# A change to a kernel

A Trainium2 kernel in Tile. Each change is traced through the code before it is run; then its result is given, and at the end why.

## The inputs

From the reference program:

~~~python
D_MODEL = 1024
BATCH = 1
SEQ = 1024
DEPTH = 1
HEAD_DIM = 64
BLOCK = 128
A_Q_HEADS = 16
A_KV_HEADS = 2
A_GROUP = A_Q_HEADS // A_KV_HEADS
A_WINDOW = 128
B_PATTERNS = ((128, 1), (512, 4), (2048, 16))
B_HEADS_PER_GROUP = 8
B_HEADS = B_HEADS_PER_GROUP * len(B_PATTERNS)
A_Q_W = A_Q_HEADS * HEAD_DIM
A_KV_W = A_KV_HEADS * HEAD_DIM
B_W = B_HEADS * HEAD_DIM
B_OUT_W = B_HEADS_PER_GROUP * HEAD_DIM
IN_W = A_Q_W + 2 * A_KV_W + 3 * B_W + 2 * D_MODEL
D_FF = -(-8 * D_MODEL // (3 * 256)) * 256
ROPE_THETA = 10000.0
LN_EPS = 1e-5
DEEPNORM_ALPHA = (2 * DEPTH) ** 0.25
DEEPNORM_BETA = (8 * DEPTH) ** -0.25
NEG_INF = -1e30
kernel_name = "hybrid_swa_sink_dilated_gated_deepnorm_adaln"
_drawn_inputs = setup_inputs
def setup_inputs(seed: int = 0) -> dict:
    key = jax.random.key(seed)
    ks = jax.random.split(key, 20)
    f32 = jnp.float32
    nrm = lambda k, shape, scale: jax.random.normal(k, shape, f32) * scale
    x = jax.random.normal(ks[0], (BATCH, SEQ, D_MODEL), f32)
    c = jax.random.normal(ks[1], (BATCH, D_MODEL), f32)
    offset = jax.random.randint(ks[2], (BATCH, 1), 0, 1024, dtype=jnp.int32)
    positions = offset + jnp.arange(SEQ, dtype=jnp.int32)[None, :]
    return {
        "x": x,
        "c": c,
        "positions": positions,
        "w_ada": nrm(ks[3], (DEPTH, D_MODEL, 6 * D_MODEL), 0.1 * D_MODEL ** -0.5),
        "b_ada": nrm(ks[4], (DEPTH, 6 * D_MODEL), 0.01),
        "w_in": nrm(ks[5], (DEPTH, D_MODEL, IN_W), D_MODEL ** -0.5),
        "sinks": nrm(ks[6], (DEPTH, A_Q_HEADS), 1.0),
        "w_branch_a": nrm(ks[7], (DEPTH, A_Q_W, D_MODEL), A_Q_W ** -0.5),
        "w_branch_b": nrm(ks[8], (DEPTH, B_OUT_W, D_MODEL), B_OUT_W ** -0.5),
        "w_o": nrm(ks[9], (DEPTH, D_MODEL, D_MODEL), DEEPNORM_BETA * D_MODEL ** -0.5),
        "ln1_g": 1.0 + nrm(ks[10], (DEPTH, D_MODEL), 0.02),
        "ln1_b": nrm(ks[11], (DEPTH, D_MODEL), 0.02),
        "w_gate_up": nrm(ks[12], (DEPTH, D_MODEL, 2 * D_FF), D_MODEL ** -0.5),
        "w_down": nrm(ks[13], (DEPTH, D_FF, D_MODEL), DEEPNORM_BETA * D_FF ** -0.5),
        "ln2_g": 1.0 + nrm(ks[14], (DEPTH, D_MODEL), 0.02),
        "ln2_b": nrm(ks[15], (DEPTH, D_MODEL), 0.02),
    }
def setup_inputs(seed=0):
    import zlib
    import numpy as np
    out = dict(_drawn_inputs(seed))
    spreads = {}
    factors = {'b_ada': 7.675,
     'sinks': 8.0,
     'ln1_g': 2.804,
     'ln1_b': 2.72,
     'ln2_g': 2.873,
     'ln2_b': 2.865}
    for name, (base, spread) in spreads.items():
        noise = np.random.default_rng([zlib.crc32(name.encode()), seed]).standard_normal(out[name].shape)
        drawn = base * np.exp(spread * noise) if base else spread * noise
        out[name] = __import__('jax').numpy.asarray(drawn.astype(out[name].dtype))
    for name, factor in factors.items():
        out[name] = (out[name] * factor).astype(out[name].dtype)
    return out
~~~

## The kernel

This version passes the check below. Parts that the changes do not touch are left out, as marked.

~~~python
import math
from contextlib import ExitStack
import numpy as np
import concourse.bass as bass
import concourse.tile as tile
from concourse import mybir
from concourse._compat import with_exitstack
F32 = mybir.dt.float32
F32R = mybir.dt.float32r
I32 = mybir.dt.int32
AF = mybir.ActivationFunctionType
OP = mybir.AluOpType
PSUM = bass.MemoryType.PSUM
DRAM = bass.MemoryType.DRAM
P = 128
T = 1024
D = 1024
KC = D // P
HD = 64
NB = T // P
TH = T // 2
A_PAIRS = 8
B_PAIRS = 4
B_DIL = (1, 4, 16)
D_FF = 2816
NF = D_FF // P
# ... lines 27 to 34 left out
class Weights:
# ... lines 36 to 39 left out
    def add(self, src, kh, scale=None, dest=None):
        self.jobs.append((src, kh, scale, dest))
    def send(self):
        while self.sent < min(len(self.jobs) if self.limit is None else self.limit, len(self.done) + self.ahead):
# ... lines 44 to 52 left out
    def step(self):
# ... lines 54 to 58 left out
        _, kh, _, dest = self.jobs[i]
        raw = self.raws.pop(i)
        if dest is None:
            hi, lo = [self.pool.tile([P, 512], F32R, name=s, tag=s, bufs=4) for s in ("w_hi", "w_lo")]
        else:
            hi, lo = dest()
        self.nc.scalar.activation(hi, raw, AF.Copy)
        self.nc.vector.tensor_tensor(lo, raw, hi, op=OP.subtract)
        self.done.append((hi, lo, kh))
        self.send()
    def prepare(self, pieces):
        while len(self.done) < min(self.used + pieces, len(self.jobs)):
# ... lines 71 to 80 left out
class Pairs:
    def __init__(self, nc, pool, wpool, source):
        self.nc, self.pool, self.wpool, self.source = nc, pool, wpool, source
        self.raws, self.sums, self.first, self.ready = {}, {}, {}, []
# ... lines 85 to 88 left out
    def first_load(self, p):
        self.first[p] = []
        for h in (H0, H1):
            raw = self.wpool.tile([P, TH], F32, name="w_raw", tag="w_raw", bufs=3)
            self.nc.sync.dma_start(raw, self.source(p, 0)[:, h])
            self.first[p].append(raw)
    def add(self, p, step, own=None):
# ... lines 96 to 100 left out
        elif step == 1:
            tt(self.sums[p][1], self.sums[p][0], r1[:, H0], op=OP.subtract)
        elif step == 2:
# ... lines 104 to 106 left out
    def weights(self, p, i):
        if self.first.get(p):
            return self.first[p].pop(0)
# ... lines 110 to 112 left out
    def split(self, p, i):
        hi, lo = [self.wpool.tile([P, 512], F32R, name=s, tag=s, bufs=4) for s in ("w_hi", "w_lo")]
        src = self.weights(p, i)
        self.nc.scalar.activation(hi, src, AF.Copy)
        self.nc.vector.tensor_tensor(lo, src, hi, op=OP.subtract)
        self.ready.append((hi, lo))
@with_exitstack
def decoder_layer(ctx: ExitStack, tc: tile.TileContext, I, out, dbg=None):
# ... lines 121 to 123 left out
    wpool = ctx.enter_context(tc.tile_pool(name="wpool", bufs=2))
    bigu = ctx.enter_context(tc.tile_pool(name="bigu", bufs=8))
# ... lines 126 to 134 left out
    def split(hi, lo, src):
        nc.scalar.activation(hi, src, AF.Copy)
        nc.vector.tensor_tensor(lo, src, hi, op=OP.subtract)
# ... lines 138 to 142 left out
    def wide(name, pool, parts=((0, 0), (0, 1), (1, 0), (1, 1))):
        ts = {(s, t, k): pool.tile([P, 4, TH], F32R, name=f"{name}{s}{t}{k}", tag="big")
              for t, k in parts for s in range(2)}
        return (lambda s, t, k: ts[s, t, k // 4][:, k % 4]), ts
    u, u_t = wide("u", bigu, ((1, 0), (0, 0), (0, 1), (1, 1)))
# ... lines 148 to 150 left out
    def mac(ps, w, m, first, last):
        nc.tensor.matmul(ps, w[0], m[0], start=first, stop=False)
        nc.tensor.matmul(ps, w[0], m[1], start=False, stop=False)
        nc.tensor.matmul(ps, w[1], m[0], start=False, stop=last)
    ws = Weights(nc, wpool)
    EARLY = 3
    early_gate_dc, lead_gate_dc = 3, 6
    def add_chunk(src, pieces, kh, scale=None, dest=None):
        for i in range(pieces):
            ws.add(src[:, i * 512:(i + 1) * 512], kh, scale, dest)
# ... lines 161 to 169 left out
    for x, _ in gate_pairs[:EARLY_PAIRS]:
# ... lines 171 to 174 left out
    late, pools = {}, {"bigu": bigu}
    def pair_dest(store, key, pool, name):
        def dest():
            if key not in store:
                store[key] = [pools[pool(key)].tile([P, 2, D], F32R, name=name, tag="big"), 0]
            hl, c = store[key]
            store[key][1] += 1
            return hl[:, 0, c * 512:(c + 1) * 512], hl[:, 1, c * 512:(c + 1) * 512]
        return dest
    for eh in range(2):
        for kp in range(4):
            add_chunk(I["w_o"][eh, kp], 2, 1, lambda eh=eh: gates[2][:, eh * 512:(eh + 1) * 512],
                      pair_dest(late, kp, lambda kp: "low", "o_hl") if eh else None)
# ... lines 188 to 208 left out
    h_d = dram.tile([NF, P, T], F32, name="h_d")
    hs_d = dram.tile([NF // 2, 4, P, TH], F32, name="hs_d")
    wt2_d = dram.tile([NF // 2, 4, P, TH], F32, name="wt2_d")
# ... lines 212 to 214 left out
    with tc.tile_pool(name="pro", bufs=2) as pro:
# ... lines 216 to 254 left out
        pc = [ps_t.tile([P, TH], F32, name="pt") for _ in range(2)]
# ... lines 256 to 292 left out
        def first_macs(j):
# ... lines 294 to 301 left out
            def low(e, k):
                mms(e, k, 0, 1)
            steps = [(high, x) for x in todo] + [(low, x) for x in todo]
# ... lines 305 to 309 left out
            hh, lh, hl = (0, 0), (1, 0), (0, 1)
            if j == 0:
                for e, t, x in ([(e, 0, hh) for e in range(3)] + [(0, 0, lh), (0, 0, hl), (3, 0, hh)]
                                + [(e, 0, x) for x in (lh, hl) for e in (1, 2)] + [(e, 1, hh) for e in range(NE)]
                                + [(e, 1, lh) for e in range(3)] + [(3, 0, lh), (3, 0, hl), (3, 1, lh)]
                                + [(e, 1, hl) for e in range(NE)]):
                    one(e, t, *x)
                return
            if j == 2:
                for es, x in ((range(NE), hh), (range(2), lh), (range(NE), hl), (range(2, NE), lh)):
# ... lines 320 to 324 left out
        def table_steps():
# ... lines 326 to 328 left out
            yield
            nc.scalar.activation(turn, ang, AF.Copy, scale=1.0 / (2.0 * math.pi), bias=ROUND)
            nc.scalar.activation(turn, turn, AF.Copy, bias=-ROUND)
            yield
            nc.vector.scalar_tensor_tensor(ang, turn, -TWO_PI[0], ang, op0=OP.mult, op1=OP.add)
            yield
            nc.vector.scalar_tensor_tensor(ang, turn, -TWO_PI[1], ang, op0=OP.mult, op1=OP.add)
            yield
            nc.vector.scalar_tensor_tensor(ang, turn, -TWO_PI[2], ang, op0=OP.mult, op1=OP.add)
            nc.vector.tensor_scalar(ang, ang, -PI_F, PI_F, op0=OP.max, op1=OP.min)
            yield
# ... lines 340 to 342 left out
            yield
        def early_high(j, part=None):
            if j not in early_w:
# ... lines 346 to 349 left out
                early[j] = [pool.tile([P, TH], F32, name=("pj", "s", "po", "pt")[j]) for _ in range(2)]
            c = slice(0, T) if part is None else HEAD[part]
            nc.scalar.activation(low_t["e", j][0][:, c], raw_t[j][:, c], AF.Copy)
        def early_low(j, part=None):
            c = slice(0, T) if part is None else HEAD[part]
            hi, lo = low_t["e", j]
            nc.vector.tensor_tensor(lo[:, c], raw_t[j][:, c], hi[:, c], op=OP.subtract)
# ... lines 357 to 408 left out
        for _ in tables:
# ... lines 410 to 414 left out
    def soon(n, fn):
        later.append([n, fn])
# ... lines 417 to 422 left out
    def flush():
        while later:
            tick()
    def gemm_u(ps, w, steps=(1, 5)):
        n = 0
        for t in range(2):
            for k in range(KC):
                mac(ps[t], w(k), (u(0, t, k), u(1, t, k)), k == 0, k == KC - 1)
                if k % 2:
# ... lines 432 to 434 left out
                    yield t if k == KC - 1 else None
    def project(e, evacuate):
        if e in early:
            ps = early.pop(e)
# ... lines 439 to 442 left out
        ps = [ps_pj.tile([P, TH], F32, name="pj") for _ in range(2)]
        for t in gemm_u(ps, w):
            if t is not None:
                evacuate(t, ps[t])
            yield
# ... lines 448 to 467 left out
    def q_stacks(e, r, box):
        def stack(res, h):
# ... lines 470 to 473 left out
            box.setdefault("q", []).append(q)
# ... lines 475 to 478 left out
    def k_stacks(e, r, box):
        def stack(res, h):
# ... lines 481 to 487 left out
            box.setdefault("kh", []).append(kh)
            box.setdefault("kl", []).append(kl)
# ... lines 490 to 507 left out
    def scores(un, qr):
# ... lines 509 to 512 left out
        pss = [ps_s.tile([P, 2, 2, P], F32, name="s") for _ in range(2)]
        blocks = [(i, 2 * qr + i, 0 if prev(2 * qr + i) else 1) for i in range(2)]
        for i, b, lo in blocks:
            for h in range(2):
                for n, ks in enumerate((khs, kls)):
                    nc.tensor.matmul(pss[h][:, i, lo:], box["q"][h][:, b * P:(b + 1) * P],
                                     ks[h][:, (b - 1 + lo) * P:(b + 1) * P], start=i == 0 and n == 0,
                                     stop=i == 1 and n == 1, skip_group_check=True)
        for h in range(2):
            for i, b, lo in blocks:
                nc.vector.tensor_tensor_reduce(
                    out=probs[:, h, i, lo:], in0=pss[h][:, i, lo:], in1=un["mask"][:, lo:], scale=-QS,
# ... lines 525 to 533 left out
    def slots_of(un, b0, b1):
        slots = []
        for b in range(b0, b1):
            if un["prev"](b):
                slots.append((b, b - 1))
            slots.append((b, b))
        return slots
    def turn_probs(un, qr):
        probs, half = un.pop(("probs", qr)), qr // 2
# ... lines 543 to 557 left out
    def weigh(un, half):
        slots = slots_of(un, 4 * half, 4 * half + 4)
        jobs, i = [], 0
        while i < len(slots):
            b, kb = slots[i]
            n = 2 if i + 1 < len(slots) and slots[i + 1][1] == kb else 1
            jobs.append((kb, i, n, (b - 4 * half) * P))
            i += n
        po = ps_o.tile([P, TH], F32, name="po")
        pts = un.pop(("pts", half))
# ... lines 568 to 596 left out
    def send_sums(p):
        es = sums.pop(("es", p))
# ... lines 599 to 603 left out
    def fetch_bcast(key, src):
        last = key in [(B_PAIRS - 1, g) for g in range(3)]
        wb = att.tile([P, T], F32, name="vt" if last else "wb", bufs=1)
        for h in range(2):
            nc.sync.dma_start(wb[h * 64:(h + 1) * 64], src[h:h + 1].to_broadcast([64, T]))
        sums[key] = wb
    def scale_a(p):
        o = outs.pop(p)
        nc.vector.tensor_tensor(o, o, sums.pop(p), op=OP.mult)
# ... lines 613 to 615 left out
    def combine_load(p):
# ... lines 617 to 619 left out
        for g, r in enumerate(B_DIL):
            for s in range(2):
                for h in range(2):
                    src = st_d[p, g, s, h].rearrange("(r b j) -> b r j", r=r, b=NB)
                    nc.sync.dma_start(st[h * 8:(h + 1) * 8, g, s].rearrange("p (r j) -> p r j", r=r), src)
# ... lines 625 to 633 left out
    def combine_weights(p):
        buf = sums.pop(p)
# ... lines 636 to 646 left out
    def combine_apply(p, g):
        og, o0, r = outs[p, g], outs[p, 0], B_DIL[g]
        nc.vector.tensor_tensor(og, og, sums.pop((p, g)), op=OP.mult)
# ... lines 650 to 659 left out
    for p in range(B_PAIRS):
        for g in range(3):
            units.append({"b": (p, g), "box": {}, "prev": see_prev[g], "mask": masks[g]})
    for p in range(A_PAIRS):
        units.append({"a": p, "kv": p // 4, "box": {}, "prev": see_prev[0], "mask": mask_a,
# ... lines 665 to 667 left out
        nc.scalar.activation(dst, ps, AF.Tanh, scale=0.5)
        nc.vector.tensor_scalar(dst, dst, 0.5, 0.5, op0=OP.mult, op1=OP.add)
    def act_sigmoid(dst, ps):
        nc.scalar.activation(dst, ps, AF.Tanh, scale=0.5)
        nc.scalar.activation(dst, dst, AF.Copy, bias=0.5, scale=0.5)
    def stream():
        for n, un in enumerate(units):
            if "b" in un:
                p, g = un["b"]
                base, r = (p * 3 + g) * 3, B_DIL[g]
                yield from k_stacks(base, r, un["box"])
                yield from values(base + 1, r, un["box"])
                yield from q_stacks(base + 2, r, un["box"])
            else:
                yield from q_stacks(36 + un["a"] + 2 * (un["a"] > 0), 1, un["box"])
                if un["a"] == 0:
                    yield from values(37, 1, kv_a)
                    yield from k_stacks(38, 1, kv_a)
            if n == 0:
                g = att.tile([P, T], F32, name="wb", bufs=1)
                yield from project(46 + lead_gate_dc, lambda t, ps: act_sigmoid(g[:, t * TH:(t + 1) * TH], ps))
                nc.sync.dma_start(ga_d[lead_gate_dc], g)
        for dc in tail_gates:
            last = dc == tail_gates[-1]
            g = att.tile([P, T], F32, name="vt" if last else "r", bufs=1)
            sigmoid = act_sigmoid if last else sigmoid_half
            yield from project(46 + dc, lambda t, ps: sigmoid(g[:, t * TH:(t + 1) * TH], ps))
            (nc.gpsimd if last else nc.sync).dma_start(ga_d[dc], g)
    lengths = [8 if n == 0 else 24 if "b" in un else 24 if un["a"] == 0 else 8 for n, un in enumerate(units)]
    ends = np.cumsum(lengths)
    total = ends[-1] + 8 * len(tail_gates)
    flow = stream()
    def pump(upto):
        while progress[0] < min(upto, total):
# ... lines 702 to 706 left out
    def tasks(n, i):
        last = unit(n - 1)
        if "b" in last and i == 0:
            send_stats(last)
            if last["b"][1] == 2:
                combine_load(last["b"][0])
        parts = (combine_shares, combine_weights, lambda p: fetch_bcast((p, 0), wt_d[p, 0]))
        if "b" in last and last["b"][1] == 2 and i > (last["b"][0] == B_PAIRS - 1):
            parts[i - 1 - (last["b"][0] == B_PAIRS - 1)](last["b"][0])
        if "a" in last and i == 2:
            send_sums(last["a"])
        if "a" in last and i == 3 and last["a"] < A_PAIRS - 1:
            fetch_bcast(last["a"], wa_d[last["a"]])
        last = unit(n - 2)
        if last.get("b", (0, 0))[1] == 2:
            p = last["b"][0]
# ... lines 723 to 726 left out
        if "a" in last and i == 1 and last["a"] < A_PAIRS - 1:
            scale_a(last["a"])
# ... lines 729 to 733 left out
    def input_sums(k, c, i):
# ... lines 735 to 747 left out
        elif i == 2:
# ... lines 749 to 756 left out
    gate_banks = early.pop(NE - 1)
    pump(1)
    g_early = att.tile([P, T], F32, name="cst", bufs=1)
    for t, ps in enumerate(gate_banks):
# ... lines 761 to 763 left out
    pump(ends[0] + LEAD + 2)
    for s in range(len(subs) + 2):
        n, i = divmod(s, 4)
        start = ends[min(n, len(units) - 1)] + LEAD if n < len(units) else total
        stop = ends[n + 1] + LEAD if n + 1 < len(units) else total
# ... lines 769 to 793 left out
    for _ in flow:
# ... lines 795 to 800 left out
    misc = ctx.enter_context(tc.tile_pool(name="misc", bufs=1, side="right", reuse_waits="tile"))
    gp_ctx = ExitStack()
    gp = gp_ctx.enter_context(tc.tile_pool(name="gp", bufs=1, side="right", reuse_waits="tile"))
    pools["low"] = low = ctx.enter_context(tc.tile_pool(name="low", bufs=6, reuse_waits="tile"))
    ph2b = ExitStack()
    mix = ph2b.enter_context(tc.tile_pool(name="mix", bufs=2, reuse_waits="tile"))
# ... lines 807 to 810 left out
    def send_parts(upto):
        while o_sent[0] < min(upto, len(o_src)) and len(o_raws) < 2:
            raw = mix.tile([P, T], F32, name="o_raw", bufs=2)
            nc.sync.dma_start(raw, o_src[o_sent[0]])
            o_raws.append(raw)
            o_sent[0] += 1
    last_wb = []
    def o_part(pool):
        raw = o_raws.pop(0)
        p = o_made[0]
        if p == A_PAIRS - 1:
            nc.vector.tensor_tensor(raw, raw, last_wb.pop(), op=OP.mult)
        hl = pool.tile([P, 2, T], F32R, name="o_hl", tag="big")
        split(hl[:, 0], hl[:, 1], raw)
        o_made[0] += 1
        send_parts(len(o_src))
        return hl
    def fetch_last():
# ... lines 829 to 831 left out
        last_wb.append(wb)
    shsc = misc.tile([P, 2, KC], F32, name="shsc")
    def ada_steps():
        for m in (2, 3, 4):
            acc = mix.tile([P, T], F32, name="acc", bufs=1)
            raws = {}
            for k in range(KC + 1):
                if k < KC:
                    raws[k] = mix.tile([P, T], F32, name="a_raw", bufs=2)
# ... lines 841 to 843 left out
                elif k > 1:
                    nc.vector.scalar_tensor_tensor(acc, raws[k - 1], c_act[:, k - 1:k], acc, op0=OP.mult, op1=OP.add)
                yield
            yield
            if m == 2:
                gt = mix.tile([P, T], F32, name="gate2", bufs=1)
                nc.sync.dma_start(gt, I["b_ada"][:, m * D:(m + 1) * D].to_broadcast([P, D]))
                hl = [mix.tile([P, T], F32R, name="a_hl", tag="a_raw", bufs=2) for _ in range(2)]
                split(*hl, acc)
                yield
                yield
                for t in range(2):
                    s = slice(t * TH, (t + 1) * TH)
                    ps = ps_2.tile([P, TH], F32, name="p2")
                    for x in range(2):
                        nc.tensor.matmul(ps, ones_r, hl[x][:, s], start=x == 0, stop=x == 1)
# ... lines 860 to 871 left out
    B = {}
    def operand(name, pool):
        B[name] = [pool.tile([P, 4, TH], F32R, name=f"{name}{s}", tag="big") for s in ("h", "l")]
    def split_to(name, k, src, eng=None):
        hi, lo = B[name]
        nc.scalar.activation(hi[:, k], src, AF.Copy)
        (eng or nc.vector).tensor_tensor(lo[:, k], src, hi[:, k], op=OP.subtract)
    def product(pieces, ps, i, first, between=None):
        hi, lo = pieces.ready.pop(0)
        b = B[PRODUCTS[i]]
        for k in range(4):
# ... lines 883 to 885 left out
            for n, (w, m) in enumerate(((hi, b[0]), (hi, b[1]), (lo, b[0]))):
                nc.tensor.matmul(ps, w[:, c], m[:, k], start=first and k == 0 and n == 0, stop=k == 3 and n == 2,
                                 skip_group_check=True)
    gw = Pairs(nc, gp, wpool, lambda p, s: I["w_in"][46 + gate_pairs[p][s]])
    for name, t, k in (("b11", 0, 0), ("b21", 0, 1), ("b22", 1, 1)):
        B[name] = [u_t[s, t, k] for s in range(2)]
    for name in ("t2", "t1", "t3"):
        operand(name, low)
    operand("t4", bigu)
# ... lines 895 to 897 left out
    def load_sums(pool, tag, n):
        for _ in range(n):
            name, k = t_todo.pop(0)
            raw = pool.tile([P, 2, TH], F32, name="xs", tag=tag, bufs=2)
            nc.sync.dma_start(raw, t_d[T_AT[name], k:k + 2].rearrange("k p c -> p k c"))
            t_raw.append((name, slice(k, k + 2), raw))
    def next_sums(n):
        for _ in range(n):
            if t_raw:
                split_to(*t_raw.pop(0))
    def piece():
        ws.step()
        gw.ready.append(ws.done[ws.used][:2])
        ws.used += 1
    load_sums(mix, "o_raw", 2)
    load_sums(mix, "a_raw", 2)
    acc, gated = {}, {}
    done, stored = [], []
    def after():
# ... lines 917 to 919 left out
        for tile, x, t, tanh in done:
# ... lines 921 to 923 left out
            stored.append(lambda tile=tile, x=x, t=t: nc.sync.dma_start(ga_d[x][:, t * TH:(t + 1) * TH], tile))
        done.clear()
    def early_gate(p):
        gated[p] = mix.tile([P, TH], F32, name="gy", tag="half", bufs=4)
        nc.scalar.activation(gated[p], acc[p][0], AF.Copy)
        nc.vector.tensor_tensor(gated[p], gated[p], acc[p].pop(1), op=OP.add)
        done.append((gated[p], gate_pairs[p][0], 0, True))
    jobs = [(p, i) for p in range(len(gate_pairs)) for i in range(2 if p < EARLY_PAIRS else 0, 7)]
    prepared = [0]
    def prepare(upto):
        while prepared[0] < min(upto, len(jobs)):
# ... lines 935 to 937 left out
            gw.split(p, i)
            prepared[0] += 1
    for _ in range(ws.used, len(ws.done)):
        gw.ready.append(ws.done[ws.used][:2])
        ws.used += 1
    for n in range(2 * EARLY_PAIRS):
        p, i = divmod(n, 2)
        acc.setdefault(p, []).append(ps_2.tile([P, TH], F32, name="p2"))
        product(gw, acc[p][i], i, True)
        while len(gw.ready) < min(3, 2 * EARLY_PAIRS - 1 - n):
# ... lines 948 to 963 left out
    def gate_pair(p, i, x, ps, g):
        first, second = gate_pairs[p]
# ... lines 966 to 968 left out
        elif i == 1:
            nc.vector.tensor_tensor(g["c11"], g["c11"], x, op=OP.add)
            done.append((g["c11"], first, 0, True))
        elif i == 2:
            g["gt"] = mix.tile([P, T], F32, name="gt", bufs=2)
            nc.scalar.activation(g["gt"][:, H0], x, AF.Copy)
        elif i == 3:
            g["sx"] = gp.tile([P, T], F32, name="sx", bufs=1)
            nc.scalar.activation(g["sx"][:, H0], x, AF.Copy)
        elif i == 4:
            nc.scalar.activation(g["sx"][:, H1], x, AF.Copy)
            nc.gpsimd.tensor_tensor(g["sx"][:, H1], g["sx"][:, H1], g["sx"][:, H0], op=OP.add)
        elif i == 5:
            nc.vector.tensor_tensor(g["gt"][:, H0], g["gt"][:, H0], x, op=OP.add)
            done.append((g["sx"][:, H1], second, 1, True))
            done.append((g["gt"][:, H0], first, 1, True))
        else:
            nc.scalar.activation(g["gt"][:, H1], x, AF.Tanh, scale=0.5)
            done.append((g["gt"][:, H1], second, 0, False))
    parts = []
    n = 0
    for p in range(len(gate_pairs)):
        ps = dict(zip("ab", acc[p])) if p in acc else {}
        g, last = {}, p == len(gate_pairs) - 1
        for i in range(7):
# ... lines 994 to 1005 left out
            if i in (2, 3, 4) and not last:
# ... lines 1007 to 1009 left out
            if last:
# ... lines 1011 to 1014 left out
                if 2 <= i < 6:
                    parts.append(o_part(bigu))
                if i >= 4:
                    ws.step()
            elif p and i in (1, 2, 4, 6) or (p == 1 and i == 3):
# ... lines 1020 to 1024 left out
    merged = [zp.tile([P, 4, T], F32, name="zt", tag="zt") for _ in range(2)]
# ... lines 1026 to 1031 left out
    def merge(b, dc, t, ps, g):
# ... lines 1033 to 1035 left out
        elif b == 1:
# ... lines 1037 to 1042 left out
    def split_merged(dcs):
        for dc in dcs:
            for t in range(2):
                split(mg(0, t, dc), mg(1, t, dc), mrg(dc, t))
# ... lines 1047 to 1049 left out
    for i, (b, dc) in enumerate(steps):
# ... lines 1051 to 1053 left out
        ps = [ps_2.tile([P, TH], F32, name="p2") for _ in range(2)]
        for n, (t, k) in enumerate([(t, k) for t in range(2) for k in range(4)] if dc not in (0, KC - 1) else
                                   [(t, k) for k in range(4) for t in range(2)]):
            s = slice(t * TH, (t + 1) * TH)
            mac(ps[t], w(k), (parts[k][:, 0, s], parts[k][:, 1, s]), k == 0, k == 3)
            if n == 3:
                ws.step()
        if i >= len(steps) - 5:
            for j in range(len(ws.done), ws.sent - 1):
                ws.scale(j)
        if i == len(steps) - 1:
            ws.step()
        if (b == 0 and 2 <= dc < 6) or (b == 1 and dc in (3, 5)):
            following.append(o_part(low))
        if b == 1 and dc == KC - 1:
            following += [o_part(low) for _ in range(2)]
        if dc == KC - 1:
            parts, following = following, []
        for t in range(2):
            merge(b, dc, t, ps[t], gts.get(i))
        next(ada, None)
        fetch_gate(i + 1)
        if i == 2 * KC + 1:
            mg, _ = wide("m", bigu)
        if i >= 2 * KC + 3:
            split_merged((i - 2 * KC - 3,))
    split_merged(range(5, 8))
    for _ in ada:
        pass
    B.clear()
    def norm_params(n):
        gb = misc.tile([P, 2, D], F32, name="gb", tag="gb")
        for i, s in enumerate("gb"):
            nc.sync.dma_start(gb[:, i], I[f"ln{n}_{s}"].to_broadcast([P, D]))
        return gb
    bst = {}
    def half_stats(tb, eh):
        if tb not in bst:
            bst[tb] = misc.tile([P, 2, 6], F32, name="bst", bufs=3)
        nc.vector.bn_stats(bst[tb][:, eh], zrow(tb)[:, eh * 512:(eh + 1) * 512])
    def moments(tb):
        mv = misc.tile([P, 2], F32, name="bmv", bufs=3)
        nc.vector.bn_aggr(mv, bst.pop(tb))
        rs = misc.tile([P, 2], F32, name="brs", bufs=3)
        nc.vector.tensor_scalar(rs[:, 0:1], mv[:, 1:2], EPS, None, op0=OP.add)
        nc.scalar.activation(rs[:, 0:1], rs[:, 0:1], AF.Sqrt)
        return mv, rs
    def norm_quick(tb, gb, dst=None):
        z = zrow(tb)
        mv, rs = moments(tb)
        nc.vector.scalar_tensor_tensor(z, z, mv[:, 0:1], gb[:, 0], op0=OP.subtract, op1=OP.mult)
        nc.vector.reciprocal(rs[:, 0:1], rs[:, 0:1])
        for c in ((slice(0, D),) if dst is None else (slice(0, 512), slice(512, D))):
            nc.vector.scalar_tensor_tensor(z[:, c], z[:, c], rs[:, 0:1], gb[:, 1, c], op0=OP.mult, op1=OP.add)
            if dst is not None:
                nc.sync.dma_start(dst[tb * P:(tb + 1) * P, c], z[:, c])
    def norm_shared(tb, gb, dst):
        z = zrow(tb)
        mv, rs = moments(tb)
        nc.vector.reciprocal(rs[:, 0:1], rs[:, 0:1])
        nc.vector.scalar_tensor_tensor(rs[:, 1:2], mv[:, 0:1], -1.0, rs[:, 0:1], op0=OP.mult, op1=OP.mult)
# ... lines 1115 to 1121 stand in the diff
    def zrow(tb):
        return zt[tb // 4][:, tb % 4, :]
    def m_blk(k, tb):
        c = slice((tb % 4) * P, (tb % 4 + 1) * P)
        return mg(0, tb // 4, k)[:, c], mg(1, tb // 4, k)[:, c]
    xr_t, XB = {}, (4, 6)
    def fetch_x(tb, eh, pool):
        xr_t[tb, eh] = pool.tile([P, 512], F32, name="xr", tag="half" if eh == 0 else "r", bufs=XB[eh])
        nc.sync.dma_start(xr_t[tb, eh], I["x"][tb * P:(tb + 1) * P, eh * 512:(eh + 1) * 512])
    def fetch_pair(tb, tag):
        pair = mix.tile([P, T], F32, name="xr2", tag=tag, bufs=2)
        for i in range(2):
            xr_t[tb + i, 0] = pair[:, i * 512:(i + 1) * 512]
            nc.sync.dma_start(xr_t[tb + i, 0], I["x"][(tb + i) * P:(tb + i + 1) * P, :512])
    def residual(ps, tb, eh):
        nc.vector.scalar_tensor_tensor(zrow(tb)[:, eh * 512:(eh + 1) * 512], xr_t.pop((tb, eh)), ALPHA, ps,
                                       op0=OP.mult, op1=OP.add)
    banks = [ps_2.tile([P, TH], F32, name="p2") for _ in range(NB)]
    for tb in range(XB[0]):
        fetch_x(tb, 0, mix)
    for kp in range(4):
        if kp in (1, 2):
            fetch_pair(2 * kp + 2, ("o_raw", "gt")[kp - 1])
        w = ws.take(2)
        for k2 in range(2):
            k = 2 * kp + k2
            for tb in range(NB):
                mac(banks[tb], m_blk(k, tb), w(k2), k == 0, k == KC - 1)
                if tb == 1 or (tb == 5 and k >= 2):
                    ws.step()
    for tb in range(NB):
        residual(banks[tb], tb, 0)
    w_late = [ws.take(2) for _ in range(4)]
    ps2x.close()
    ph2b.close()
    gx = ctx.enter_context(tc.tile_pool(name="gx", bufs=2, side="right", reuse_waits="tile"))
    x2_ctx = ExitStack()
    x2p = x2_ctx.enter_context(tc.tile_pool(name="x2p", bufs=1, side="right", reuse_waits="tile"))
    ps_f = ctx.enter_context(tc.tile_pool(name="ps_f", bufs=6, space=PSUM, reuse_waits="tile"))
    ps_x = ctx.enter_context(tc.tile_pool(name="ps_x", bufs=2, space=PSUM, reuse_waits="tile"))
    lnpp = misc.tile([P, 2, KC], F32, name="lnpp")
    nc.sync.dma_start(lnpp.rearrange("p a b -> p (a b)"), I["ln1_pp"])
    nc.vector.tensor_tensor(lnpp, lnpp, shsc[:, 1:2].to_broadcast([P, 2, KC]), op=OP.mult)
    nc.vector.tensor_tensor(lnpp[:, 1], lnpp[:, 1], shsc[:, 0], op=OP.add)
    def normalize(tb):
        z = zrow(tb)
        mv, rs = moments(tb)
        nc.vector.reciprocal(rs[:, 0:1], rs[:, 0:1])
        nc.vector.scalar_tensor_tensor(rs[:, 1:2], mv[:, 0:1], -1.0, rs[:, 0:1], op0=OP.mult, op1=OP.mult)
        nc.scalar.activation(z, z, AF.Identity, bias=rs[:, 1:2], scale=rs[:, 0:1])
    def gain(tb, gb1):
        nc.gpsimd.tensor_tensor(zrow(tb), zrow(tb), gb1[:, 0], op=OP.mult)
        nc.gpsimd.tensor_tensor(zrow(tb), zrow(tb), gb1[:, 1], op=OP.add)
    def turned(dst, t, dc):
        px = ps_x.tile([P, 4, P], F32, name="px")
        for i in range(4):
            nc.tensor.transpose(px[:, i, :], zt[t][:, i, dc * P:(dc + 1) * P], ident)
        nc.scalar.activation(dst, px.rearrange("p a b -> p (a b)"), AF.Identity,
                             bias=lnpp[:, 1, dc:dc + 1], scale=lnpp[:, 0, dc:dc + 1])
    raw11 = low.tile([P, 4, TH], F32, name="raw11", tag="big")
    raw21 = x2p.tile([P, 4, TH], F32, name="raw21")
    def early_input(dc):
        name, raw, k = ("b11", raw11, dc) if dc < 4 else ("b21", raw21, dc - 4)
        if name not in B:
            operand(name, bigu)
        turned(raw[:, k], 0, dc)
        split_to(name, k, raw[:, k], nc.gpsimd)
    gu = Pairs(nc, gx, wpool, lambda p, s: I["w_gate_up"][s * NF + p])
    INPUT_AT = {4: (7,), 5: (3, 5, 7), 6: (3, 5, 7), 7: (3,)}
    spare = misc.tile([P, 4, TH], F32, name="spare", tag="gb")
# ... lines 1192 to 1194 left out
    for tb in range(NB):
        half_stats(tb, 0)
        ps = ps_f.tile([P, TH], F32, name="pf")
# ... lines 1198 to 1210 left out
        if tb in (3, 4):
            gu.split(tb - 3, 0)
            gu.split(tb - 3, 1)
# ... lines 1214 to 1217 left out
    for name, pool in (("t2", bigu), ("t1", bigu), ("t3", low), ("b22", low)):
        operand(name, pool)
    raw_t2 = low.tile([P, 4, TH], F32, name="raw_t2", tag="big")
# ... lines 1221 to 1229 left out
    def late_rest(name, ks=range(4)):
        if name not in B:
            operand(name, low)
        for k in ks:
            r12, r22 = late[k]
            split_to(name, k, {"t2": raw_t2[:, k], "t1": raw11[:, k], "t3": r12, "b22": r22, "t4": raw21[:, k]}[name])
    def early_gate(p):
        gated[p] = spare[:, 0] if p == 1 else wpool.tile([P, TH], F32, name="w_raw", tag="w_raw", bufs=3)
        nc.scalar.activation(gated[p], acc[p][0], AF.Copy)
        nc.vector.tensor_tensor(gated[p], gated[p], acc[p].pop(1), op=OP.add)
    opening = [(p, i) for p in range(EARLY_PAIRS) for i in range(2)] + [(0, 2), (0, 3), (0, 4)]
    for n, (p, i) in enumerate(opening[:-3]):
        acc.setdefault(p, []).append(ps_f.tile([P, TH], F32, name="pf"))
        product(gu, acc[p][i], i, True, (lambda: late_input(n - 1)) if 1 <= n <= 4 else None)
        if 1 <= n <= 4:
            late_rest("t1", (n - 1,))
            late_rest("t2", (n - 1,))
        if n:
            gu.split(*opening[n + 3])
        if n in (2, 4, 6):
            early_gate(n // 2 - 1)
        if n == 2:
            gu.first_load(3)
        if n == 5:
            late_rest("t3")
        if n == 6:
            late_rest("b22")
        if n == 7:
            for k in range(4):
                nc.vector.tensor_tensor(raw21[:, k], raw21[:, k], raw_t2[:, k], op=OP.subtract)
    jobs = [(p, i) for p in range(NF) for i in range(2 if p < EARLY_PAIRS else 0, 7)]
    prepared = [3]
    def g_prepare(upto):
        while prepared[0] < min(upto, len(jobs)):
            p, i = jobs[prepared[0]]
            if i == 5 and p > 1:
                gu.add(p, 3)
            gu.split(p, i)
            prepared[0] += 1
    def last_ada():
        acc5 = misc.tile([P, T], F32, name="gate5", bufs=1)
        for k in range(KC):
            raw = ev.tile([P, T], F32, name="a_raw", bufs=1)
            nc.scalar.dma_start(raw, I["w_ada"][k * P:(k + 1) * P, 5 * D:])
            yield
            yield
            yield
            if k == 0:
                nc.vector.tensor_scalar(acc5, raw, c_act[:, 0:1], None, op0=OP.mult)
            else:
                nc.vector.scalar_tensor_tensor(acc5, raw, c_act[:, k:k + 1], acc5, op0=OP.mult, op1=OP.add)
            yield
        hl = [ev.tile([P, T], F32R, name=n, tag=n, bufs=1) for n in ("a_raw", "a_lo")]
        split(*hl, acc5)
        yield
        nc.sync.dma_start(acc5, I["b_ada"][:, 5 * D:].to_broadcast([P, D]))
        yield
        for t in range(2):
            s = slice(t * TH, (t + 1) * TH)
            ps = ps_x.tile([P, TH], F32, name="px")
            for x in range(2):
                nc.tensor.matmul(ps, ones_r, hl[x][:, s], start=x == 0, stop=x == 1)
            nc.vector.tensor_tensor(acc5[:, s], ps, acc5[:, s], op=OP.add)
        nc.vector.tensor_scalar(acc5, acc5, 1.0, None, op0=OP.add)
        gates[5] = acc5
    ada = last_ada()
    NP = NF // 2
    ORDER = (0, 1, 2, 3, 5, 4, 6)
    sets = [(kind, j) for kind in "wh" for j in range(NP)]
    def sum_set(kind, j, x, y):
        for i, halves in enumerate((x, y)):
            f = 2 * j + i
            src = I["w_down"][f * P:(f + 1) * P, :] if kind == "w" else h_d[f]
            for t in range(2):
                nc.scalar.dma_start(halves[t], src[:, t * TH:(t + 1) * TH])
        for _ in range(5):
# ... lines 1306 to 1330 stand in the diff
            tiles.append(gx.tile([P, TH], F32, name="s3", bufs=1))
            return tiles[:2], tiles[2:]
        if lane == 1:
            tiles = [ev.tile([P, T], F32, name=n, tag=n, bufs=1) for n in ("a_raw", "a_lo")]
        else:
            gb = misc.tile([P, 2, D], F32, name="gb", tag="gb")
# ... lines 1337 to 1347 stand in the diff
    DN = 7 * NP
    def dn_load(upto):
        while len(dn_raw) < min(upto, DN):
            u = len(dn_raw)
            i, j = ORDER[u // NP], u % NP
            raw = gx.tile([P, 2, TH], F32, name="dn", tag="r1" if u % 2 else "r2", bufs=2)
            dn_raw[u] = raw
            f = 2 * j + (i in (1, 5, 6))
            rows = slice(f * P, (f + 1) * P)
            nc.sync.dma_start(raw[:, 0], {0: h_d[f][:, H0], 1: h_d[f][:, H0], 2: hs_d[j, 0], 3: hs_d[j, 3], 4: hs_d[j, 1],
# ... lines 1358 to 1369 stand in the diff
        ps = dict(zip("ab", acc.pop(p))) if p in acc else {}
        if p == 1:
            x2_ctx.close()
            ev = ctx.enter_context(tc.tile_pool(name="ev", bufs=1, side="right", reuse_waits="tile"))
        s, g = {}, [None, None]
        def kept(name):
            if p:
                return ev.tile([P, TH], F32, name=name, bufs=4 if name == "g" else 1)
            return x2p.tile([P, TH], F32, name="r", tag="r", bufs=6)
        for i in range(7):
            if (p, i) in jobs:
                g_prepare(n + 3)
            if (p, i) == (0, 5):
                early_gate(3)
            bank = "abacaca"[i]
            if bank not in ps and (p, i) in jobs:
                ps[bank] = ps_f.tile([P, TH], F32, name="pf")
            if (p, i) in jobs:
                product(gu, ps[bank], i, i in (0, 1, 3))
                n += 1
            x = ps.get(bank)
            if i in (0, 2):
                g[i // 2] = gated.get(p) if i == 0 else None
                if not g[i // 2]:
                    g[i // 2] = kept("g")
                    nc.scalar.activation(g[i // 2], x, AF.Copy)
            if (p, i) == (0, 2):
                g_prepare(4)
                late_rest("t4")
            if i in (3, 4):
                s[i] = kept(f"c{i}")
                nc.scalar.activation(s[i], x, AF.Copy)
            if i in (1, 5):
                t = i // 5
                if t or p not in gated:
                    nc.vector.tensor_tensor(g[t], g[t], x, op=OP.add)
                if t or p:
                    nc.scalar.activation(g[t], g[t], AF.Silu)
            if i == 4:
                nc.gpsimd.tensor_tensor(s[4], s[4], s[3], op=OP.add)
            if i == 6:
                nc.vector.tensor_tensor(g[0], g[0], x, op=OP.mult)
                nc.vector.tensor_tensor(g[1], g[1], s[4], op=OP.mult)
                for t in range(2):
                    nc.sync.dma_start(h_d[p][:, t * TH:(t + 1) * TH], g[t])
# ... lines 1415 to 1421 stand in the diff
            else:
                if i == 0:
                    dn_load(2)
                if i >= 3:
                    dn_prepare(2 * i - 4, 4)
            sums_ahead(p, i)
            if p == 3 and i == 0:
                gb1 = norm_params(1)
            if p > 1:
                next(ada, None)
            if i == 6 and 3 <= p < 3 + NB:
                gain(p - 3, gb1)
    gb2 = norm_params(2)
    def dn_add(tb, eh, ps, first):
        es = slice(eh * 512, (eh + 1) * 512)
        z = zrow(tb)[:, es]
        tmp = ev.tile([P, TH], F32, name="g", bufs=4)
        nc.vector.tensor_tensor(tmp, ps, gates[5][:, es], op=OP.mult)
        nc.vector.scalar_tensor_tensor(z, z, ALPHA if first else 1.0, tmp, op0=OP.mult, op1=OP.add)
# ... lines 1441 to 1447 stand in the diff
        bst[tb] = st8[:, tb * 12:(tb + 1) * 12].rearrange("p (a b) -> p a b", a=2)
    bank_a = [ps_f.tile([P, TH], F32, name="pf") for _ in range(4)]
    bank, ends = None, []
    for n, i in enumerate(ORDER[:-1]):
# ... lines 1452 to 1482 stand in the diff
            ends.append(norm_shared(4 + t, gb2, out))
def _chunks(w, kc):
    n = w.shape[1] // P
    return np.ascontiguousarray(w.reshape(kc, P, n, P).transpose(2, 1, 0, 3).reshape(n, P, kc * P))
def _layout(a):
    x = a["x"][0]
    w_in = a["w_in"][0]
    half = np.arange(HD // 2)
    perm = np.concatenate([half[:16], half[:16] + 32, half[16:], half[16:] + 32])
    def rot(w):
        return w.reshape(D, -1, HD)[:, :, perm].reshape(D, -1)
    qa, ka, va, qb, kb, vb, ga, gb = np.split(w_in, np.cumsum([1024, 128, 128, 1536, 1536, 1536, 1024]), axis=1)
    cols = []
    for p in range(B_PAIRS):
        for g in range(3):
            c = slice(g * 512 + p * P, g * 512 + (p + 1) * P)
            cols += [rot(kb[:, c]), vb[:, c], rot(qb[:, c])]
    cols += [rot(qa[:, :P]), va, rot(ka), rot(qa[:, P:]), ga, gb]
    wa = a["w_ada"][0]
    wb = a["w_branch_a"][0]
    i = np.arange(P)[:, None]
    j = np.arange(P)[None, :]
    cur, strict, incl = i >= j, j > i, j >= i
    bias = lambda m: np.where(m, 0.0, NEG).astype(np.float32)
    lane = np.arange(P) % HD
    fi = 16 * (lane // 32) + lane % 16
    freq = np.stack([(10000.0 ** (-fi / 32.0)), np.where(lane % 32 < 16, -1.0, 1.0),
                     np.full(P, np.pi / 2)], 1).astype(np.float32)
    f = np.ascontiguousarray
    return {
        "x": x,
        "xT": f(x.T.reshape(KC, P, T)),
        "c": f(a["c"][0].reshape(KC, P).T),
        "positions": a["positions"],
        "w_ada_m": f(wa[:, :2 * D].reshape(D, 2, KC, P).transpose(2, 3, 1, 0).reshape(KC, P, 2 * D)),
        "w_ada": wa,
        "b_ada": a["b_ada"],
        "b_ada_pp": f(a["b_ada"][0].reshape(48, P).T),
        "w_in": _chunks(np.concatenate(cols, axis=1), KC),
        "sinks": a["sinks"],
        "w_branch_a": f(np.stack([_chunks(wb[:512], 4), _chunks(wb[512:], 4)])),
        "w_branch_b": _chunks(a["w_branch_b"][0], 4),
        "w_o": f(a["w_o"][0].reshape(4, 2, P, 2, 512).transpose(3, 0, 2, 1, 4).reshape(2, 4, P, 1024)),
        "ln1_g": a["ln1_g"], "ln1_b": a["ln1_b"],
        "ln1_pp": f(np.concatenate([a["ln1_g"][0].reshape(KC, P).T, a["ln1_b"][0].reshape(KC, P).T], axis=1)),
        "w_gate_up": _chunks(a["w_gate_up"][0], KC),
        "w_down": a["w_down"][0],
        "ln2_g": a["ln2_g"], "ln2_b": a["ln2_b"],
        "k_ident": np.eye(P, dtype=np.float32),
        "k_mask": f(np.stack([bias(strict), bias(incl), bias(cur)], 1)),
        "k_mask_c": bias(cur & (i // 64 == j // 64)),
        "k_freq": f(freq),
    }
def kernel(**inputs):
    import concourse.bacc as bacc
    from concourse.bass_utils import run_bass_kernel_spmd
    arrays = _layout({k: np.asarray(v) for k, v in inputs.items()})
    nc = bacc.Bacc("TRN2", target_bir_lowering=False, num_devices=1, dynamic_dma_scratch_size=2048)
    feed, aps = {}, {}
    for name, a in arrays.items():
        a = np.ascontiguousarray(a)
        feed[f"in_{name}"] = a
        aps[name] = nc.dram_tensor(f"in_{name}", a.shape, mybir.dt.from_np(a.dtype), kind="ExternalInput").ap()
    out = nc.dram_tensor("out", (T, D), F32, kind="ExternalOutput").ap()
# ... lines 1547 to 1550 left out
~~~

## The check

Each version is built for the chip and then run in the instruction-level simulator with its race detector on. The run must end, and the outputs must be finite and agree with the reference within bounds. A version can fail by a data race, a semaphore race, a deadlock, NaN or inf, wrong values, a read of memory that it has not written, or a refusal by the build. The simulator fills memory that was never written with NaN and refuses most reads of bytes that still belong to an earlier tile. Tile gives a tile its slot at its first write; tiles of one tag take their slots in the order in which the code first writes them, while other ready work may be reordered; a deadlock over slots is found when the kernel is built.

## Change 1, to the kernel above

~~~diff
--- before.py
+++ after.py
@@ -1115,7 +1115,7 @@
         nc.scalar.activation(z, z, AF.Identity, bias=rs[:, 1:2], scale=rs[:, 0:1])
         def finish():
             nc.vector.tensor_tensor(z, z, gb[:, 0], op=OP.mult)
-            nc.gpsimd.tensor_tensor(z, z, gb[:, 1], op=OP.add)
+            nc.vector.tensor_tensor(z, z, gb[:, 1], op=OP.add)
             nc.sync.dma_start(dst[tb * P:(tb + 1) * P], z)
         return finish
     zt = [zp.tile([P, 4, T], F32, name="zt", tag="zt") for _ in range(2)]
@@ -1306,25 +1306,34 @@
             yield
         (x0, x1), (y0, y1) = x, y
         tt = nc.vector.tensor_tensor
+        while not granted():
+            yield
         if kind == "w":
             tt(x0, x1, x0, op=OP.subtract)
             tt(x1, y1, x1, op=OP.subtract)
             yield
+            while not granted():
+                yield
             tt(y1, y1, x0, op=OP.subtract)
             tt(y0, y0, y1, op=OP.subtract)
         else:
             tt(y1, x1, y1, op=OP.add)
             tt(x1, x0, x1, op=OP.subtract)
             yield
+            while not granted():
+                yield
             tt(x0, y1, x0, op=OP.subtract)
             tt(y0, y0, x0, op=OP.subtract)
         yield
         yield
         for i, tile in enumerate((x0, x1, y0, y1)):
             nc.sync.dma_start((wt2_d if kind == "w" else hs_d)[j, i], tile)
-        for _ in range(4):
-            yield
-    lanes = [None] * 3
+        for _ in range(5):
+            yield
+    lanes, slot = [None] * 3, [False]
+    def granted():
+        free, slot[0] = slot[0], False
+        return free
     def lane_tiles(lane):
         if lane == 0:
             tiles = [wpool.tile([P, TH], F32, name="w_raw", tag="w_raw", bufs=3) for _ in range(3)]
@@ -1337,11 +1346,12 @@
             tiles = [gb[:, 0], gb[:, 1]]
         return [[x[:, H0], x[:, H1]] for x in tiles]
     def sums_ahead(p, i):
+        slot[0] = i in (0, 1, 5, 6)
         for lane, first in enumerate((4, 8, 11)):
             if lanes[lane] and next(lanes[lane], "end") == "end":
                 lanes[lane] = None
             if (not lanes[lane] and (p, i) > (first, 0) and p < (20, NF + 1, 20)[lane] and sets
-                    and (sets[0][0] == "w" or 2 * sets[0][1] + 1 < p)):
+                    and (sets[0][0] == "w" or 2 * sets[0][1] + 1 < p - (i < 3))):
                 lanes[lane] = sum_set(*sets.pop(0), *lane_tiles(lane))
                 next(lanes[lane])
     dn_raw, dn_op = {}, {}
@@ -1358,12 +1368,29 @@
                                           5: hs_d[j, 2], 6: h_d[f][:, H1]}[i])
             nc.sync.dma_start(raw[:, 1], {0: I["w_down"][rows, H0], 1: I["w_down"][rows, H0], 2: wt2_d[j, 3], 3: wt2_d[j, 0],
                                           4: wt2_d[j, 1], 5: I["w_down"][rows, H1], 6: wt2_d[j, 2]}[i])
+    places = ["bigu"] * 8 + ["low"] * 6 + ["w"] * 2
+    def dn_place(u):
+        if u == 33:
+            places.insert(0, "a")
+        place = places.pop(0)
+        places.append(place)
+        if place == "w":
+            hi, lo = [[wpool.tile([P, 512], F32R, name=s, tag=s, bufs=4) for _ in range(2)] for s in ("w_hi", "w_lo")]
+            for i in range(2):
+                split(hi[i], lo[i], dn_raw[u][:, i])
+            return hi, lo
+        if place == "a":
+            hl = [ev.tile([P, 2, TH], F32R, name=n, tag=n, bufs=1) for n in ("a_raw", "a_lo")]
+        else:
+            op = pools[place].tile([P, 2, 2, TH], F32R, name="dn", tag="big")
+            hl = [op[:, x] for x in range(2)]
+        split(*hl, dn_raw[u])
+        return [[x[:, i] for i in range(2)] for x in hl]
     def dn_prepare(upto, ahead):
         while len(dn_op) < min(upto, DN):
             u = len(dn_op)
             dn_load(u + 1)
-            dn_op[u] = pools["bigu" if u % 14 < 8 else "low"].tile([P, 2, 2, TH], F32R, name="dn", tag="big")
-            split(dn_op[u][:, 0], dn_op[u][:, 1], dn_raw[u])
+            dn_op[u] = dn_place(u)
             dn_load(u + 1 + ahead)
     n = 0
     for p in range(NF):
@@ -1415,7 +1442,7 @@
             if (p, i) == (0, 4):
                 nc.scalar.activation(g[0], g[0], AF.Silu)
             if p + 1 < NF:
-                if i == 4 and p + 2 < NF:
+                if i == 5 and p + 2 < NF:
                     gu.load(p + 2)
                 if i in (2, 3, 4) and p:
                     gu.add(p + 1, i - 2)
@@ -1441,7 +1468,7 @@
     def dn_mac(ps, u, t, first, last):
         op, c = dn_op[u], slice(t * P, (t + 1) * P)
         for n, (x, y) in enumerate(((0, 0), (0, 1), (1, 0))):
-            nc.tensor.matmul(ps, op[:, x, 0, c], op[:, y, 1], start=first and n == 0, stop=last and n == 2,
+            nc.tensor.matmul(ps, op[x][0][:, c], op[y][1], start=first and n == 0, stop=last and n == 2,
                              skip_group_check=True)
     st8 = gx.tile([P, TH], F32, name="s3", bufs=1)
     for tb in range(NB):
@@ -1452,31 +1479,35 @@
         if i in (1, 3):
             bank = [(ps_f, ps_x)[t // 2].tile([P, TH], F32, name=("pf", "px")[t // 2]) for t in range(4)]
         ps = bank if i % 2 else bank_a
-        for j in range(NP):
+        tb0, eh, first = {0: (0, 0, True), 1: (0, 0, False), 2: (0, 1, True), 3: (4, 1, True), 4: (4, 1, False),
+                          5: (0, 1, False)}[i]
+        shared = NP - 3 if i == 4 else NP
+        for j in range(shared):
             u = n * NP + j
-            dn_prepare(u + 12, 4)
+            dn_prepare(u + (12 if u < 3 else 14 if u < 22 else 15), 4)
             for t in range(4):
                 dn_mac(ps[t], u, t, i in (0, 1, 3) and j == 0, j == NP - 1)
             sums_ahead(NF, 1)
-            if i == 4:
-                if 1 <= j < 9 and j % 2:
-                    ends.append(norm_shared(j // 2, gb2, out))
-                elif 1 <= j < 9:
-                    ends.pop(0)()
-        tb0, eh, first = {0: (0, 0, True), 1: (0, 0, False), 2: (0, 1, True), 3: (4, 1, True), 4: (4, 1, False),
-                          5: (0, 1, False)}[i]
+            if i == 4 and j in (3, 5):
+                ends.append(norm_shared(j // 2 - 1, gb2, out))
+            elif ends:
+                ends.pop(0)()
+        dn_prepare(n * NP + NP + 14, 4)
         for t in range(4):
+            for j in range(shared, NP):
+                dn_mac(ps[t], n * NP + j, t, False, j == NP - 1)
             dn_add(tb0 + t, eh, ps[t], first)
             if not first:
                 half_stats(tb0 + t, eh)
-    dn_prepare(DN, 4)
     for t in range(4):
         for j in range(NP):
             dn_mac(bank_a[t], 6 * NP + j, t, False, j == NP - 1)
+            if t < 2 and j == 5:
+                ends.append(norm_shared(2 + t, gb2, out))
+        while ends:
+            ends.pop(0)()
         dn_add(4 + t, 0, bank_a[t], True)
         half_stats(4 + t, 0)
-        while ends:
-            ends.pop(0)()
         if t == 3:
             norm_quick(7, gb2, out)
         else:
~~~

### Trace

1. The diff in order.
 - `norm_shared.finish`: the last add moves from `nc.gpsimd` to `nc.vector`, on `z` and `gb`, both SBUF.
 - `sum_set`: two `while not granted()` waits around the subtractions, and 5 trailing yields instead of 4.
 - `lanes, slot` and `granted()`: one Python flag, cleared when read.
 - `sums_ahead`: sets `slot[0] = i in (0, 1, 5, 6)`. The start condition for "h" sets becomes `2*j + 1 < p - (i < 3)`.
 - `places`/`dn_place`: dn operands take 8 bigu slots, 6 low slots, 2 pairs of `w_hi`/`w_lo`, and from u = 33 also the `a_raw`/`a_lo` tiles of `ev`.
 - `gu.load(p + 2)` moves from i == 4 to i == 5.
 - `dn_mac` indexes `op[x][0]` and `op[y][1]`.
 - Final loop: lookahead 12/14/15, a `shared` tail for i == 4, a new order for `ends`.

2. `finish` on VectorE. Both inputs are SBUF tiles over all 128 partitions, starting in the same quadrant, with an SBUF output. The operands are legal. The multiply before it is on the same engine and writes the same `z`; Tile tracks that dependency. Closed.

3. Shapes in `dn_place`. For bigu/low, `op` is [P,2,2,TH], `hl[x] = op[:, x]` is [P,2,TH], and `dn_raw[u]` is [P,2,TH], so `split` matches. The return value is indexed `[x][i]`, giving [P,TH]. For "w", `hi[i]` is [P,512] and 512 = TH, so `op[x][i]` is the same. For "a", two [P,2,TH] F32R tiles hold 1024 words, the size of the [P,T] tiles under those tags. `op[x][0][:, c]` with c 128 wide is the stationary operand; `op[y][1]` with 512 columns is one bank wide. Closed.

4. Does an operand take a slot before its earlier user is consumed in code order? Before u = 33 the period is 16. At trip u >= 22 the call `dn_prepare(u + 15)` creates at most op u+14, which takes the place of op u-2 (or u-3 with period 17), whose macs are already written. At 14 ahead the margin is larger. Op 30 takes the `w` tiles of op 14; four buffers hold two ops of two tiles. Ops 33, 50 and 67 share "a"; op 50 is created at u = 36, after op 33's macs. Closed for dn operands against each other.

5. The tail of i == 4: n = 5, u = 55..62 in the loop, then `dn_prepare(5*11 + 11 + 14)` is capped at DN = 77. Op 76 takes the place of op 59, already multiplied. Ops 63..65 are used in the t loop, per bank, with the stop on j == 10. For n = 6 the ops 66..76 all exist. Closed.

6. Sum sets: who writes what the dn loads read? The readers are `hs_d[j, 0]`, `hs_d[j, 3]`, `hs_d[j, 2]`, `hs_d[j, 1]` for j = u % NP, with NP = 11, so j runs 0..10. The only printed writer is `nc.sync.dma_start((wt2_d if kind == "w" else hs_d)[j, i], tile)` in `sum_set`. Sets are popped in order from `[(kind, j) for kind in "wh" for j in range(NP)]`, so ("h", 10) is the last of 22.

7. Hand run of the start condition, with NF = 22.
 - ("h", 0): 1 < p - (i < 3). It can pass long before w sets end.
 - ("h", 5): 11 < p - (i < 3). It passes at p = 12, i >= 3, or p = 13 on.
 - ("h", 9): 19 < p - (i < 3). It passes at p = 20, i >= 3; only lane 1 is open there, as lanes 0 and 2 need p < 20.
 - ("h", 10): 21 < p - (i < 3). At p = 21 with i = 6 this is 21 < 21, false.
 - After the pair loop the only call is `sums_ahead(NF, 1)`: p = 22, i = 1, so p - 1 = 21 and 21 < 21 is false on every trip.
 Under the old condition that call gave 21 < 22, true, so the last set ran there. With the new term it never starts.

8. Could another line fill `hs_d[10]`? `h_d` is written for all p by `nc.sync.dma_start(h_d[p]...)`, but that is another DRAM tile. No other printed line writes `hs_d`. The later loop has no call with i >= 3 and p = 22. `sets` therefore keeps one entry to the end, and nothing asserts that it is empty. The suspicion does not close.

9. First reader of the hole. ORDER[2] = 2, so u = 32 loads `hs_d[10, 0]` into `raw[:, 0]`. `dn_prepare` with `ahead` 4 loads index u+4, so op 28 triggers it, at u = 15 of the final loop (u + 14 = 29). That DMA takes bytes that no instruction ever writes. `split` then takes the raw to hi and lo, and `dn_mac` accumulates them into second-half banks. Units 43, 54 and 65 read the other three parts.

10. Does "a" collide with lane 1, which also uses `a_raw` and `a_lo`? Op 33 is created at u = 20. A set on lane 1 lives 13 calls or a few more. If ("h", 9) starts at p = 20, i = 3, there are about 11 calls left in the pair loop and 20 in the final loop before op 33, enough to end it. If sets are backed up by the grants the margin narrows, but that is possible rather than certain. Since ("h", 10) never starts, it cannot hold the tiles.

11. The grants themselves. `slot[0]` is True once per call at i in (0, 1, 5, 6), and always at `sums_ahead(NF, 1)`. One lane takes it, the others wait for a later call, and `next` returns each time by a yield. No Python loop spins. Delay to other h sets could add more reads ahead of writes of the same kind.

12. `gu.load(p + 2)` at i == 5: the body is left out, and `gu.add(p + 1, i - 2)` at i = 2..4 concerns pair p+1, already loaded. No fault is shown there. `ends`: norm_shared(0) and (1) are appended at j = 3, 5 of i == 4; eh 0 and 1 of tb 0..3 have had `half_stats` by then, through i = 1 and i = 5, so `bst` exists. norm_shared(2) and (3) follow at t < 2, j == 5, and are popped in the same t. Closed.

13. Weighing. Step 7 is certain on every schedule: the last h set is not created, and `hs_d[10]` is read without ever being written. Simulator memory of that kind holds NaN, which would also reach the sums, but the first event is the read of unwritten bytes. The lane/"a" clash is only possible. The forecast is a read of memory never written, with NaN as the neighbouring label.

Verdict before the run: it reads memory that it has not written, or goes out of bounds (chance of passing: 4 in 100).

### Result

The version produced NaN or inf.

~~~text
NonfiniteError: hs_d_118 has 65536 nan elements, 100%
~~~

## Trying a fix

Step 7 found it: ("h", 10) never starts. The message's 65536 NaN elements of `hs_d_118` equal one [P, TH] part, 128 x 512, as step 9's load takes. `sums_ahead(NF, 1)` must pass i >= 3 with `slot[0]` still true; i = 5 does both.

~~~diff
--- before.py
+++ after.py
@@ -1488,5 +1488,5 @@
             for t in range(4):
                 dn_mac(ps[t], u, t, i in (0, 1, 3) and j == 0, j == NP - 1)
-            sums_ahead(NF, 1)
+            sums_ahead(NF, 5)
             if i == 4 and j in (3, 5):
                 ends.append(norm_shared(j // 2 - 1, gb2, out))
~~~

With i = 5 the test reads 21 < 22 and every trip still grants. By hand count ("h", 9) ends on the sixth final call, so ("h", 10) starts at u = 5 and stores at u = 13. The load of unit 32 comes at u = 15, and op 33 takes `a_raw` and `a_lo` at u = 20, after the set ends at u = 18. The margin before unit 32 is two trips, which leaves a small risk of a miscount or a fault hidden until now. Chance of passing: 88 in 100.

The patched version passed the check.

The run confirms that `sums_ahead(NF, 5)` cures the fault; the patched version was not run on a chip. It adds no ordering and gives up no part of the change: the term `(i < 3)` still acts in the pair loop, and the trips after it grant as before. The pass does not prove the forecast's start, store and end trips one by one, since no message reports them. The code shows no second call to mend.

## Why change 1 failed

The deciding rule is in the code: a set is created only by a call of `sums_ahead` that passes its start condition, and nothing after the loops catches up on what is left in `sets`. Before the change, the calls after the pair loop passed that condition for the last set, and this protected the reads of its parts.

A chip would be harmed: the product would use whatever bytes lie there (not run).

The trace in hindsight. The cause was right, but the kind named first was not. Steps 7 to 9 decided it, and their numbers recount.

The forecast of step 13, "a read of memory never written", missed the label: the message is a `NonfiniteError`, so the read of the unwritten bytes was reported as NaN, which the trace set down as "the neighbouring label".

Step 10 left a clash over `a_raw` and `a_lo` possible. In the patched version ("h", 10) does run, in lane 1 and so in those tiles, and that version passed in the simulator. Step 12 rested on the left-out body of `gu.load`.

To carry over. When a change tightens the start condition of deferred work, evaluate it for the last item with the arguments of the calls after the main loop, and check that each item is started and has stored its results, in the order of the code, before those results are read.
